# A change to a kernel

A Trainium2 kernel in raw Bass. Each change is traced through the code before it is run; then its result is given, and at the end why.

## The inputs

From the reference program:

~~~python
D_MODEL = 1024
BATCH = 1
SEQ = 256
DEPTH = 1
HEAD_DIM = 64
SWA_Q_HEADS = 8
SWA_KV_HEADS = 2
SWA_GROUP = SWA_Q_HEADS // SWA_KV_HEADS
WINDOW = 128
FOX_HEADS = 4
MLA_HEADS = 4
MLA_Q_RANK = 256
MLA_KV_RANK = 128
MLA_NOPE_DIM = 64
MLA_ROPE_DIM = 32
MLA_V_DIM = 64
ROPE_THETA = 10000.0
REL_BUCKETS = 32
REL_MAX_DIST = 128
D_FF = 2816
CONV_WIDTH = 3
Q_BLOCK = 128
EPS = 1e-6
NEG_INF = -1e30
SWA_WIDTH = SWA_Q_HEADS * HEAD_DIM
FOX_WIDTH = FOX_HEADS * HEAD_DIM
MLA_WIDTH = MLA_HEADS * MLA_V_DIM
MIX_WIDTH = SWA_WIDTH + FOX_WIDTH + MLA_WIDTH
SWA_COLS = (SWA_Q_HEADS + 2 * SWA_KV_HEADS) * HEAD_DIM
FOX_COLS = 3 * FOX_HEADS * HEAD_DIM + FOX_HEADS
MLA_COLS = MLA_Q_RANK + MLA_KV_RANK + MLA_ROPE_DIM
IN_COLS = SWA_COLS + FOX_COLS + MLA_COLS
MLA_QK_DIM = MLA_NOPE_DIM + MLA_ROPE_DIM
DEPTH_2 = 2
N_SB_HEADS = 8
N_MOBA_HEADS = 8
N_ATT_HEADS = N_SB_HEADS + N_MOBA_HEADS
ATT_W = N_ATT_HEADS * HEAD_DIM
SB_QBLOCK = 128
MOBA_BLOCK = 256
MOBA_TOPK = 3
NEG = -1e30
def setup_inputs(seed=0):
    out = dict(first_inputs(seed))
    for name, value in second_inputs(seed + 1).items():
        if name != "x":
            out[name + "_2"] = value
    return out
def setup_inputs(seed=0):
    import zlib
    import numpy as np
    out = dict(_drawn_inputs(seed))
    spreads = {}
    factors = {'swa_sinks': 3.27, 'conv_b': 2.961, 'ret_gn_2': 4.108}
    for name, (base, spread) in spreads.items():
        noise = np.random.default_rng([zlib.crc32(name.encode()), seed]).standard_normal(out[name].shape)
        drawn = base * np.exp(spread * noise) if base else spread * noise
        out[name] = __import__('jax').numpy.asarray(drawn.astype(out[name].dtype))
    for name, factor in factors.items():
        out[name] = (out[name] * factor).astype(out[name].dtype)
    return out
~~~

## The kernel

This version passes the check below. Parts that the changes do not touch are left out, as marked.

~~~python
import math
from contextlib import ExitStack
import concourse.bass as bass
import numpy as np
from concourse import mybir
F32 = mybir.dt.float32
F32R = mybir.dt.float32r
ACT = mybir.ActivationFunctionType
ALU = mybir.AluOpType
P = 128
S = 256
D = 1024
DT = D // P
FF = 2816
FT = FF // P
# ... lines 16 to 18 left out
NEG = -1e30
HD = 64
# ... lines 21 to 25 left out
RAW_SLOTS, SPLIT_SLOTS = 4, 2
# ... lines 27 to 34 left out
LAT0, LAT1, KA, QA0, ROWS0, ROWS1, MLA, QA1, QF, KF = range(10)
# ... lines 36 to 39 left out
EARLY_MIXED = 6
# ... lines 41 to 45 left out
        self.name, self.n, self.kt, self.nb, self.per_unit = name, n, kt, nb, per_unit
# ... lines 47 to 67 left out
def lay_out_phases():
    out, chunk, unit = {}, 0, 0
    for name, n, kt, nb, per in PHASES:
        ph = out[name] = Phase(name, n, kt, nb, per, chunk, unit)
        chunk, unit = chunk + n, unit + ph.units
    return out
PH = lay_out_phases()
ORDER = list(PH.values())
CHUNKS = sum(ph.n for ph in ORDER)
def phase_of(chunk):
    for ph in ORDER:
# ... lines 79 to 86 stand in the diff
    for at, steps_, f in ADA_STEPS:
        if at == name:
            return n + sum(f(i) for i in range(c))
        n += sum(f(i) for i in range(steps_))
def ada_here(name, c):
    return ADA_AT[name](c) if name in ADA_AT else 0
COLS = {}
# ... lines 94 to 101 left out
ARENA = 17152
# ... lines 103 to 109 stand in the diff
RET = [("q", 2048), ("k", 2048), ("v", 4096)] + TAB3 + [("inner", 1536), ("t", 2048), ("sq", 1024), ("g", 2048), ("rb", S)]
TAB1_AT = sum(n for _, n in ATT1[:ATT1.index(TAB1[0])])
TAB2_AT = sum(n for _, n in ATT2[:ATT2.index(TAB2[0])])
TAB3_AT = sum(n for _, n in RET[:RET.index(TAB3[0])])
class Step:
    def __init__(self, j, i=None):
        self.j, self.i = j, i
    def n(self, f):
        if self.i is None:
            return f(self.j)
        by = f(self.j + UNROLL) - f(self.j)
        return self.i * by + f(self.j) if by else f(self.j)
# ... lines 122 to 135 left out
PRE, LATENT, GROUP, GROUP_F, POST, FFNPRE, FFNPOST, L0, L0F, L1, L1F, FINAL = range(12)
# ... lines 137 to 140 left out
def norm_tiles(norm):
    return sum(NORM_GROUPS[norm])
def scaled_before(norm):
    return sum(norm_tiles(i) for i in range(norm))
def tiles_before(norm):
    return sum(norm_tiles(i) for i in SPLITS if i < norm)
def x_before(norm):
    return sum(norm_tiles(i) for i in RESIDUALS if i < norm)
def groups_before(norm):
    return sum(len(NORM_GROUPS[i]) for i in range(norm))
def gathered_before(norm):
    return sum(additions(i, n) for i in range(norm) for n in NORM_GROUPS[i])
def additions(norm, n):
    if norm in (PRE, GROUP, FFNPRE, L0):
        return 0
    return max(n - 1 - 3, 0)
def group_of(norm, k):
    at = 0
    for g, n in enumerate(NORM_GROUPS[norm]):
        if k < at + n:
            return g
        at += n
# ... lines 163 to 173 stand in the diff
    with ctx:
        def sb(name, n, dt=F32, parts=P):
            return ctx.enter_context(nc.sbuf_tensor(name, [parts, n], dt))
        def sem(name):
            return ctx.enter_context(nc.semaphore(name))
# ... lines 179 to 182 left out
        hid_hi, hid_lo = sb("hid_hi", FT * S, F32R), sb("hid_lo", FT * S, F32R)
        x = sb("x", DT * S)
        cols = sb("cols", NCOLS)
        ident, ones = sb("ident", P), sb("ones", S)
# ... lines 187 to 192 left out
        head_stat = sb("head_stat", 3 * 16)
        ret_stat, v_sums = sb("ret_stat", 2 * 32), sb("v_sums", 24)
        arena = sb("arena", ARENA)
        cond_silu = arena[:, ADA0 - D:ADA0]
        ada_raw = [arena[:, ADA0 + i * CHUNK:ADA0 + (i + 1) * CHUNK] for i in range(2)]
        def parts(table, end=ADA0 - D):
# ... lines 199 to 204 left out
        e0, a1, ff, a2, rt = parts(EARLY), parts(ATT1), parts(FFN), parts(ATT2), parts(RET, ARENA)
        a2["e"], a2["pT"] = arena[:, ADA0:ADA0 + 3072], arena[:, ADA0 + 3072:ADA0 + 3840]
# ... lines 207 to 212 stand in the diff
            return cols[0:rows, o + j:o + j + n]
# ... lines 214 to 224 stand in the diff
        raw_in = [sem(f"raw_in{i}") for i in range(RAW_SLOTS)]
# ... lines 226 to 231 left out
        ada_sum, ada_out, cond_in, cond_ready = (sem(n) for n in ("ada_sum", "ada_out", "cond_in", "cond_ready"))
        ones_filled, band_ps, band_ready = sem("ones_filled"), sem("band_ps"), sem("band_ready")
        sq_ready, ssum_ready, pre_added = sem("sq_ready"), sem("ssum_ready"), sem("pre_added")
# ... lines 235 to 239 left out
        rot_ready, rot_done, f_in, f_ln, f_ready = (sem(n) for n in (
            "rot_ready", "rot_done", "f_in", "f_ln", "f_ready"))
        scores, scores_read, exps, probs, trans, trans_out, pv, att_out, o_hi, o_tiles = (sem(n) for n in (
            "scores", "scores_read", "exps", "probs", "trans", "trans_out", "pv", "att_out", "o_hi", "o_tiles"))
# ... lines 244 to 251 left out
        def units_done(eng, unit):
            for b in range(2):
                n = (unit + 1 - b) // 2
                if n > 0:
                    eng.wait_ge(lin_free[b], n)
# ... lines 257 to 259 left out
        def leave(ins, unit):
            return ins.then_inc(lin_free[unit % 2], 1)
        def v3(ap, n):
            return ap.rearrange("p (a b) -> p a b", a=n)
# ... lines 264 to 267 left out
        hh, hl = h_hi[:, :], h_lo[:, :]
# ... lines 269 to 275 stand in the diff
            POST: (e0["y"], e0["sq"], e0["y"], lambda k: col("post", k), None, None, None),
            FFNPRE: (x[:, :], e0["sq"], e0["y"], lambda k: col("ffnpre", k), no_shift, hh, hl),
# ... lines 278 to 301 left out
        heads1 = [swa_head(n) for n in range(4)] + [mla_head(n) for n in range(4)] + [swa_head(n) for n in range(4, 8)] \
# ... lines 303 to 305 left out
        for n in range(8, 16):
            heads2.append(dict(parts=[(half(a2["q"], n // 2, n % 2), half(a2["k"], n // 2, n % 2))],
                               bias=(mask2[:, 0:P], mask2[:, P:384]), sink=None,
# ... lines 309 to 311 left out
        def three_of(ap, n):
            return ap[:, n % 3 * 384:(n % 3 + 1) * 384]
        def head_stats(n):
# ... lines 315 to 320 stand in the diff
        AT_DECAY = {11 + h: h for h in range(RET_H)}
# ... lines 322 to 340 left out
        block = ctx.enter_context(nc.Block())
        @block.sync
        def _(sp):
# ... lines 344 to 349 left out
            def load_ada(step, f):
                slot = f(step.j) % 2
                if f(step.j) >= 2:
                    sp.wait_ge(ada_out, step.n(lambda c: f(c) - 1))
                sp.dma_start(ada_raw[slot], dram["ada"][bass.ds(step.n(lambda c: f(c) * P), P), :]).then_inc(ada_in[slot], 16)
            def weights_of(ph):
                def load(step):
# ... lines 357 to 360 left out
                    src = dram[ph.name][bass.ds(step.n(lambda c: c * P), P), 0:n]
                    sp.dma_start(raw[slot][:, 0:n], src).then_inc(raw_in[slot], 16)
                return load
            def phase(ph):
# ... lines 365 to 375 stand in the diff
                        load(Step(c))
                        for m in range(ada_here(ph.name, c - 2) if c >= 2 else 0):
# ... lines 378 to 380 left out
            for ph in ORDER:
                if ph.name == "up":
                    sp.wait_ge(h_tiles, tiles_before(FFNPRE))
# ... lines 384 to 389 stand in the diff
                sp.wait_ge(x_tiles, x_before(FINAL) + k + DT // 2)
                cut = slice(k * S, (k + DT // 2) * S)
# ... lines 392 to 394 left out
        def _(pool):
# ... lines 396 to 428 left out
                        nc.gpsimd.tensor_tensor(rt["sq"][:, 0:512], rt["sq"][:, 0:512], rt["sq"][:, 512:1024], ALU.add)\
                            .then_inc(ret_added, 1)
                if i == FFNPRE:
                    steps(pool, PH["up"].n, 2, 1, hidden)
        @block.scalar
        def _(act):
            chain = [0]
            def link(ins):
                chain[0] += 1
                ins.then_inc(act_chain, 1)
                act.wait_ge(act_chain, chain[0])
# ... lines 440 to 478 left out
            nc.scalar.activation(busy[:, :], ones[:, :], ACT.Copy).then_inc(busy_ready, 1)
# ... lines 480 to 484 left out
            nc.scalar.activation(band, tra[0][0:8, 0:BAND], ACT.Copy).then_inc(band_ready, 1)
            warm_root(PRE)
# ... lines 487 to 492 stand in the diff
                act.wait_ge(scores_read, base + n + 1)
                if sink is not None:
                    nc.scalar.activation(hs[:, 6:8], hs[:, 2:4], ACT.Exp, bias=sink)
# ... lines 496 to 516 stand in the diff
                leave(nc.scalar.activation(to, bank[:, 0:to.shape[1]], ACT.Copy, scale=scale), UNIT_OF[c])
            qscale, mla_scale = HD ** -0.5, (HD + ROPE) ** -0.5
# ... lines 519 to 531 left out
            nc.scalar.activation(warm[:, LATENT:LATENT + 1], ones[:, 0:1], ACT.Exp)
# ... lines 533 to 553 stand in the diff
                else:
                    act.wait_ge(half_done, 2 * (MLA + 1))
# ... lines 556 to 558 left out
            hi(QA1, ahead=0)
# ... lines 560 to 605 stand in the diff
            hi(out0 + 3)
            hi(out0 + 4)
            def copy_units(ph, norm):
                per = ph.per_unit
                def leave_unit(step):
# ... lines 611 to 615 left out
                    nc.scalar.activation(NORM[norm][1][:, cut], bank, ACT.Square).then_inc(sq_ready, w // S)
# ... lines 617 to 640 left out
            hi(SPLIT_AHEAD[FFNPRE], ahead=1)
# ... lines 642 to 649 stand in the diff
                return cols[:, bass.ds(v, 1)]
# ... lines 651 to 872 left out
        def _(pe):
# ... lines 874 to 938 left out
            def keep_busy(n, bank=tra[1]):
                for _ in range(n):
                    nc.tensor.matmul(bank[:, 0:S], busy[:, 0:P], busy[:, :], start=True, stop=True)
            def sums(i, wait=0, bank=tra[1]):
                sq, k0, added = NORM[i][1], 0, gathered_before(i)
                keep_busy(wait, bank)
                for g, n in enumerate(NORM_GROUPS[i]):
# ... lines 946 to 948 left out
                    if i == PRE:
# ... lines 950 to 956 stand in the diff
                            ins = nc.tensor.matmul(sums_bank(i)[:, 2 * g + r:2 * g + r + 1], sq[:, k * S + r * P:k * S + r * P + P], ones[:, 0:1],
                                                   start=k == 0 and r == 0, stop=k0 + n == norm_tiles(i) and k == todo[-1] and r == 1,
                                                   skip_group_check=True)
                    k0 += n
                ins.then_inc(ssum_ready, 1)
# ... lines 962 to 968 left out
            def norm(i, wait=8, chain=14, tiles=8, bank=tra[1]):
                sums(i, wait, bank)
# ... lines 971 to 978 stand in the diff
            pe.wait_ge(onehot_in, 16)
            nc.tensor.matmul(tra[0][0:8, 0:BAND], col("rel", 0, 8, BUCKETS + 1), onehot, start=True, stop=True).then_inc(band_ps, 1)
            pe.wait_ge(ones_filled, 1)
            norm(PRE, 0, 8, 4)
            def score_head(n, base, head):
                out = sco[n % 2]
                if n >= 2:
                    pe.wait_ge(scores_read, base + n - 1)
                first, todo = True, []
                for q, k in head["parts"]:
                    todo.append((out[:, 0:P], q[:, 0:P], k[:, 0:P]))
                    todo.append((out[:, P:384], q[:, P:S], k))
                for m, (o, q, k) in enumerate(todo):
                    ins = nc.tensor.matmul(o, q, k, start=first, stop=m == len(todo) - 1, skip_group_check=True)
                    first = False
                ins.then_inc(scores, 1)
# ... lines 995 to 1002 left out
            def values(n, pT, v, pair):
                h = n % 2
                if pair >= 2 and h == 0:
                    if pair - 2 < PAIRS1:
                        pe.wait_ge(att_out, pair - 1)
                    else:
                        pe.wait_ge(o_tiles, pair - 1 - PAIRS1)
                o = att[pair % 2][HD * h:HD * h + HD, 0:S]
                nc.tensor.matmul(o, v(0), pT[:, 0:S], start=True, stop=False, skip_group_check=True)
                nc.tensor.matmul(o[:, P:S], v(1), pT[:, S:384], start=False, stop=True, skip_group_check=True)\
                    .then_inc(pv, 1)
# ... lines 1014 to 1024 left out
            def bank_free(unit):
                if unit >= 2:
                    pe.wait_ge(lin_free[unit % 2], unit // 2)
                return lin[unit % 2]
# ... lines 1029 to 1048 left out
            def value_rows(c, after):
                whi, wlo = weights(ph.chunk0 + c, Step(c), ph)
                for r in range(2):
# ... lines 1052 to 1054 left out
                    for k in range(4):
# ... lines 1056 to 1062 left out
                        ins = nc.tensor.matmul(out, h_lo[:, t:t + P], whi[:, w], start=False, stop=c == ROWS1 and k == 3,
                                               skip_group_check=True)
                        if r == 1 and k in (1, 3):
                            ins.then_inc(half_done, 1)
# ... lines 1067 to 1099 stand in the diff
            def rotate_keys():
# ... lines 1101 to 1112 stand in the diff
            def latent(unit, at, w0, tiles, width):
                for n, k in enumerate(tiles):
# ... lines 1115 to 1130 left out
            latent(1, 0, 2 * P, (0, 1), wide).then_inc(half_done, 1)
# ... lines 1132 to 1167 stand in the diff
            mixed = (hid_hi, hid_lo)
# ... lines 1169 to 1174 left out
            pe.wait_ge(scores_read, HEADS1)
# ... lines 1176 to 1179 left out
            for b in range(DT):
                if b == DT // 2:
                    second_half(ph, Step(4))
                for k in range(2):
# ... lines 1184 to 1187 left out
                    if k == 0 and b in (3, 7):
# ... lines 1189 to 1195 stand in the diff
                by_feature(ph, Step(0), (h_tiles, tiles_before(i)))
# ... lines 1197 to 1232 left out
                nc.tensor.matmul(att[r % 2][:, :], a2["perm"], rotated(r), start=True, stop=True).then_inc(rot_ready, 1)
# ... lines 1234 to 1293 left out
                        ins = nc.tensor.matmul(ssum[:, r:r + 1], rt["sq"][:, f * S + r * P:f * S + r * P + P], ones[:, 0:1],
                                               start=f == 0 and r == 0, stop=f == 1 and r == 1, skip_group_check=True)
# ... lines 1296 to 1324 left out
        def _(dve):
            chain = [0]
            def link(ins):
                chain[0] += 1
                ins.then_inc(dve_chain, 1)
                dve.wait_ge(dve_chain, chain[0])
            tt, stt, ts = nc.vector.tensor_tensor, nc.vector.scalar_tensor_tensor, nc.vector.tensor_scalar
            def lo(chunk, step=None, ph=None, ahead=None):
                if chunk >= CHUNKS or chunk in SPLIT_AHEAD.values() and ahead is None:
                    return
                of, c = phase_of(chunk)
                at = (lambda f: f(chunk)) if step is None else (lambda f: step.n(lambda c: f(ph.chunk0 + c + 1)))
                s = chunk % SPLIT_SLOTS
                for half, (a, b) in enumerate(of.halves(c)):
                    if ahead in (0, 1) and half != ahead:
                        continue
                    dve.wait_ge(hi_ready, at(lambda k: 2 * k + half + 1))
                    tt(w_lo[s][:, a:b], raw[chunk % RAW_SLOTS][:, a:b], w_hi[s][:, a:b].bitcast(F32), ALU.subtract)\
                        .then_inc(split_ready, 1)
# ... lines 1344 to 1412 left out
            def pieces(name, step):
                for m in range(ada_here(name, step.j)):
                    piece(step, lambda c, m=m: ada_before(name, c) + m)
# ... lines 1416 to 1423 left out
            dve.wait_ge(sq_ready, 8)
            link(tt(sq[:, 1024:1536], sq[:, 1024:1536], sq[:, 1536:2048], ALU.add))
            link(tt(sq[:, 0:512], sq[:, 0:512], sq[:, 1024:1536], ALU.add))
            tt(sq[:, 0:S], sq[:, 0:S], sq[:, S:2 * S], ALU.add).then_inc(pre_added, 1)
            norm_h(PRE, lambda: lo(0))
            def rotary(n, tile, cos, sin, nt):
                dve.wait_ge(rot_ready, n + 1)
                rot = ROT_BANK[n][:, 0:nt * S]
                link(tt(v3(tile, nt), v3(tile, nt), over(cos, nt), ALU.mult))
# ... lines 1433 to 1440 stand in the diff
                dve.wait_ge(scores, base + n + 1)
                if n >= 3:
                    dve.wait_ge(trans, base + n - 2)
                first = NEG * 3 if head["sink"] is None else head["sink"]
                nc.vector.tensor_tensor_reduce(s[:, 0:P], out[:, 0:P], head["bias"][0], 1.0, first, ALU.add, ALU.max, hs[:, 0:1])
                link(nc.vector.tensor_tensor_reduce(s[:, P:384], out[:, P:384], head["bias"][1], 1.0, first, ALU.add, ALU.max,
                                                    hs[:, 1:2]))
                ts(hs[:, 2:4], hs[:, 0:2], -1.0, None, ALU.mult).then_inc(scores_read, 1)
            def weigh_head(n, base, head, a):
                hs = head_stats(n)
                s = three_of(a["s"], n)
                dve.wait_ge(exps, base + n + 1)
                total = hs[:, 4:6]
                if head["sink"] is not None:
                    link(tt(hs[:, 8:10], hs[:, 4:6], hs[:, 6:8], ALU.add))
                    total = hs[:, 8:10]
                link(nc.vector.reciprocal(hs[:, 10:12], total))
                ts(s[:, 0:P], s[:, 0:P], hs[:, 10:11], None, ALU.mult)
                ts(s[:, P:384], s[:, P:384], hs[:, 11:12], None, ALU.mult).then_inc(probs, 1)
            def softmax_heads(heads, base, a, pair_out, after_first=None):
                score_head(0, base, heads[0], a)
                for n in range(len(heads)):
# ... lines 1463 to 1466 left out
                        pair_out((n - 3) // 2)
# ... lines 1468 to 1536 stand in the diff
            lo(out0 + 4)
# ... lines 1538 to 1541 left out
            dve.wait_ge(post_out, 4 - W_OUT_UNITS)
# ... lines 1543 to 1549 stand in the diff
                j = step.j - 1
                bank = lin[(ph.unit0 + j) % 2]
# ... lines 1552 to 1862 left out
    w_in = [blocks(m[:, :256]), blocks(np.concatenate([m[:, 256:384], np.tile(m[:, 384:416], (1, 4))], 1)),
            chunks(a[:, 512:640], P), blocks(a[:, order[:256]])]
# ... lines 1865 to 1872 left out
    mixed = np.concatenate([order, np.arange(768, 1024), np.arange(512, 768)])
# ... lines 1874 to 1884 left out
    at = [D * part + D // 2 * kind for kind in range(2) for part in range(2)]
    qkv = np.concatenate([i["att_w_qkv_2"][0][:, a:a + D // 2] for a in at] + [i["att_w_qkv_2"][0][:, 2 * D:]], 1)
# ... lines 1887 to 1899 left out
    turn = np.arange(P)[:, None] % 32
# ... lines 1901 to 1909 left out
        "sinks": np.tile(i["swa_sinks"][0][heads], (P, 1)),
# ... lines 1911 to 1914 left out
def program(nc, arrays):
    dram = {n: nc.dram_tensor(f"in_{n}", a.shape, F32, kind="ExternalInput").ap() for n, a in arrays.items()}
    dram["out"] = nc.dram_tensor("out_0", (P, DT * S), F32, kind="ExternalOutput").ap()
# ... lines 1918 to 1931 left out
~~~

## The check

Each version is built for the chip and then run in the instruction-level simulator with its race detector on. The run must end, and the outputs must be finite and agree with the reference within bounds. A version can fail by a data race, a semaphore race, a deadlock, NaN or inf, wrong values, a read of memory that it has not written, or a refusal by the build. The simulator fills memory that was never written with NaN and refuses most reads of bytes that still belong to an earlier tile.

## Change 1, to the kernel above

~~~diff
--- before.py
+++ after.py
@@ -79,8 +79,9 @@
         if chunk < ph.chunk0 + ph.n:
             return ph, chunk - ph.chunk0
 ADA_PIECES = 24
-ADA_STEPS = [("up", 22, lambda c: c % 2), ("down", 16, lambda c: int(c % 2 or c < 4)),
-             ("qkv", 12, lambda c: int(c < 5)), ("gu0", 22, lambda c: int(c % 2 or c == 0)), ("dn0", 16, lambda c: int(c % 2 or c < 4))]
+ADA_STEPS = [("w_in", 10, lambda c: int(c in (KA, QA0))), ("up", 22, lambda c: c % 2), ("down", 16, lambda c: c % 2),
+             ("qkv", 12, lambda c: int(c < 5)), ("att_o", 4, lambda c: int(c >= 2)),
+             ("gu0", 22, lambda c: int(c % 2 or c == 0)), ("dn0", 16, lambda c: c % 2)]
 ADA_AT = {name: f for name, _, f in ADA_STEPS}
 def ada_before(name, c):
     n = 0
@@ -103,7 +104,7 @@
 ADA0 = ARENA - 2 * CHUNK
 EARLY = [("y", 2048), ("sq", 2048)]
 ATT1 = [("qa", 1024), ("qf", 512), ("qn", 512), ("ka", 256), ("kf", 512), ("v", 2 * V_COLS), ("kn", 512), ("v_m", 512),
-        ("qr", 256), ("s", 1152), ("pT", 768), ("lat", 768), ("kr", 256), ("f_q", 256), ("f_k", 256), ("gate", 512),
+        ("qr", 256), ("s", 1536), ("pT", 768), ("lat", 768), ("kr", 256), ("f_q", 256), ("f_k", 256),
         ("bias", 2048)] + TAB1
 FFN = EARLY + [("u", 1024), ("g", 512), ("hid", 512)]
 ATT2 = [("q", 2048), ("k", 2048), ("v", 2048)] + TAB2 + [("z", 384 * 8), ("s", 1152)]
@@ -163,11 +164,6 @@
 HEADS1, HEADS2 = 16, 8
 SB_HEADS, STICK = 8, 4
 PAIR_TILE = [0, 1, 4, 5, 2, 3, 6, 7]
-SLOTS = [(0, None, None), (1, None, None), (2, 0, None), (3, 1, None), (None, 2, 0), (None, 3, 1),
-         (4, None, 2), (5, None, 3), (6, 4, None), (7, 5, 4), (8, 6, 5), (9, 7, 6), (10, 8, 7), (11, 9, 8), (None, 10, 9),
-         (12, 11, 10), (13, None, 11), (14, 12, None), (15, 13, 12), (None, 14, 13), (None, 15, 14), (None, None, 15)]
-SLOT_AT = {ROWS0: 0, ROWS1: 2, MLA: 4, QA1: 6, QF: 9, KF: 12}
-AFTER_W_IN = 15
 FILL = 3
 def build(nc, dram):
     ctx = ExitStack()
@@ -207,6 +203,7 @@
         a2["rot"] = diag[:, 0:2 * S]
         rt["rot"] = rt["t"][:, 0:2 * S]
         band, onehot = arena[0:8, 4096:4096 + BAND], arena[0:BUCKETS + 1, 4096 + BAND:4096 + 2 * BAND]
+        a1["gate"] = a1["lat"][:, 0:2 * S]
         a1["mixed"], a1["sq"] = arena[:, ADA0:ADA0 + DT * S], arena[:, ADA0 + DT * S:ADA0 + 2 * DT * S]
         def col(name, j, n=1, rows=P):
             o = COLS[name][0]
@@ -214,11 +211,11 @@
         psum = [ctx.enter_context(nc.psum_tensor(f"psum{i}", [P, 512], F32)) for i in range(8)]
         lin, sco, tra, att = psum[0:2], psum[2:4], psum[4:6], psum[6:8]
         ssum, rbc = sco[0][:, 0:6], sco[1][:, 0:S]
-        turned, side = tra
+        turned, side = tra, att[1]
         def sums_bank(i):
-            return {LATENT: side, GROUP: side, GROUP_F: turned, POST: side}[i][:, 0:6] if i in (LATENT, GROUP, GROUP_F, POST) else ssum
+            return {LATENT: side, GROUP: side, GROUP_F: turned[0], POST: side}[i][:, 0:6] if i in (LATENT, GROUP, GROUP_F, POST) else ssum
         def spread_bank(i, g):
-            return {LATENT: side, GROUP: side, GROUP_F: turned}[i][:, g * S:(g + 1) * S] if i in (LATENT, GROUP, GROUP_F) else rbc
+            return {LATENT: side, GROUP: side, GROUP_F: turned[0]}[i][:, g * S:(g + 1) * S] if i in (LATENT, GROUP, GROUP_F) else rbc
         x_in = [sem(f"x_in{i}") for i in range(2)]
         cols_in, tab1_in, tab2_in, tab3_in = (sem(n) for n in ("cols_in", "tab1_in", "tab2_in", "tab3_in"))
         onehot_in, ident_in, band_out, bias_in, y_out = sem("onehot_in"), sem("ident_in"), sem("band_out"), sem("bias_in"), sem("y_out")
@@ -269,7 +266,7 @@
         no_shift = lambda k: None
         NORM = {
             PRE: (x[:, :], e0["sq"], e0["y"], lambda k: col("pre", k), no_shift, hh, hl),
-            LATENT: (a1["lat"], a1["sq"], a1["lat"], lambda k: col("qlat", k) if k < 2 else col("kvlat", 0), no_shift, hid_hi, hid_lo),
+            LATENT: (a1["lat"], a1["s"], a1["lat"], lambda k: col("qlat", k) if k < 2 else col("kvlat", 0), no_shift, hid_hi, hid_lo),
             GROUP: (a1["mixed"], a1["sq"], a1["mixed"], lambda k: col("group", k), no_shift, hid_hi, hid_lo),
             GROUP_F: (a1["mixed"][:, EARLY_MIXED * S:], a1["sq"][:, EARLY_MIXED * S:], a1["mixed"][:, EARLY_MIXED * S:],
                       lambda k: col("group", EARLY_MIXED + k), no_shift, hid_hi[:, EARLY_MIXED * S:], hid_lo[:, EARLY_MIXED * S:]),
@@ -315,6 +312,11 @@
             return head_stat[:, 16 * (n % 3):16 * (n % 3) + 16]
         def two(ap, n):
             return ap[:, n % 2 * 384:(n % 2 + 1) * 384]
+        def pair_of(ap, p):
+            return ap[:, p % 2 * 768:(p % 2 + 1) * 768]
+        def pair_stats(p, what):
+            o = 24 * (p % 2) + 4 * ("max", "neg", "sum", "sink", "total", "part").index(what)
+            return head_stat[:, o:o + 4]
         def ret_head(first):
             return lambda c: (c - first) // 2 if c >= first and (c - first) % 2 == 0 and c < first + 2 * RET_H else None
         AT_SCORES = {10 + h: h for h in range(RET_H)}
@@ -365,11 +367,11 @@
                 load = weights_of(ph)
                 def one(step):
                     load(step)
-                    if ph.name == "w_in" and step.j == 3:
+                    if ph.name == "w_in" and step.j == 1:
                         sp.dma_start(cond_silu, dram["cond"]).then_inc(cond_in, 16)
                     if ph.name == "w_in" and step.j == 2:
                         sp.dma_start(arena[:, TAB1_AT:TAB1_AT + dram["tab1"].shape[1]], dram["tab1"]).then_inc(tab1_in, 16)
-                    for m in range(ada_here(ph.name, step.j)):
+                    for m in range(ada_here(ph.name, step.j) if ph.name != "att_o" else 0):
                         load_ada(step, lambda c, m=m: ada_before(ph.name, c) + m)
                 if ph.name == "qkv":
                     for c in range(ph.n):
@@ -384,6 +386,9 @@
                     sp.dma_start(arena[:, TAB2_AT:TAB2_AT + dram["tab2"].shape[1]], dram["tab2"]).then_inc(tab2_in, 16)
                 if ph.name == "gu0":
                     sp.wait_ge(o_tiles, 8)
+                    for c in range(PH["att_o"].n):
+                        for m in range(ada_here("att_o", c)):
+                            load_ada(Step(c), lambda c, m=m: ada_before("att_o", c) + m)
                     sp.dma_start(arena[:, TAB3_AT:TAB3_AT + dram["tab3"].shape[1]], dram["tab3"]).then_inc(tab3_in, 16)
                 phase(ph)
             for k in (0, DT // 2):
@@ -487,6 +492,8 @@
             hi(0)
             root(PRE)
             round_h(PRE)
+            act.wait_ge(cond_in, 16)
+            nc.scalar.activation(cond_silu, cond_silu, ACT.Silu).then_inc(cond_ready, 1)
             def exp_head(n, base, a, sink):
                 hs = head_stats(n)
                 s = three_of(a["s"], n)
@@ -496,21 +503,27 @@
                 nc.scalar.activation(s[:, 0:P], s[:, 0:P], ACT.Exp, bias=hs[:, 2:3], accum_out=hs[:, 4:5])
                 nc.scalar.activation(s[:, P:384], s[:, P:384], ACT.Exp, bias=hs[:, 3:4], accum_out=hs[:, 5:6])\
                     .then_inc(exps, 1)
-            def copy_turned(n):
-                act.wait_ge(trans, n + 1)
-                if n >= 2:
-                    act.wait_ge(pv, n - 1)
-                nc.scalar.activation(two(a1["pT"], n), turned[:, 0:384], ACT.Copy).then_inc(trans_out, 1)
-            def slot(i):
-                score, turn, value = SLOTS[i]
-                if turn is not None:
-                    copy_turned(turn)
-                if score is not None:
-                    exp_head(score, 0, a1, heads1[score]["sink"])
-                if value is not None and value % 2:
-                    act.wait_ge(att_out, value // 2 + 1)
-                    k = PAIR_TILE[value // 2] * S
-                    nc.scalar.activation(a1["sq"][:, k:k + S], a1["mixed"][:, k:k + S], ACT.Square).then_inc(sq_ready, 1)
+            def exp_pair(p):
+                for h in range(2):
+                    n = 2 * p + h
+                    neg, sums_, sinks = (pair_stats(p, w)[:, 2 * h:2 * h + 2] for w in ("neg", "sum", "sink"))
+                    s = pair_of(a1["s"], p)[:, 384 * h:384 * h + 384]
+                    act.wait_ge(scores_read, n + 1)
+                    if heads1[n]["sink"] is not None:
+                        nc.scalar.activation(sinks, neg, ACT.Exp, bias=heads1[n]["sink"])
+                    nc.scalar.activation(s[:, 0:P], s[:, 0:P], ACT.Exp, bias=neg[:, 0:1], accum_out=sums_[:, 0:1])
+                    nc.scalar.activation(s[:, P:384], s[:, P:384], ACT.Exp, bias=neg[:, 1:2], accum_out=sums_[:, 1:2])\
+                        .then_inc(exps, 1)
+            def copy_pair(p):
+                for h in range(2):
+                    act.wait_ge(trans, 2 * p + h + 1)
+                    if p and h == 0:
+                        act.wait_ge(pv, 2 * p)
+                    nc.scalar.activation(a1["pT"][:, 384 * h:384 * h + 384], turned[h][:, 0:384], ACT.Copy).then_inc(trans_out, 1)
+            def square_pair(p):
+                act.wait_ge(att_out, p + 1)
+                k = PAIR_TILE[p] * S
+                nc.scalar.activation(a1["sq"][:, k:k + S], a1["mixed"][:, k:k + S], ACT.Square).then_inc(sq_ready, 1)
             def leave_features(c, to, scale=1.0):
                 act.wait_ge(half_done, 2 * (c + 1))
                 bank = lin[UNIT_OF[c] % 2]
@@ -533,21 +546,20 @@
             round_h(LATENT)
             leave_features(QA0, a1["qa"][:, 0:512], qscale)
             hi(ROWS1, ahead=0)
-            slot(0)
+            exp_pair(0)
             hi(ROWS1, ahead=1)
-            slot(1)
             def leave_rows(r):
                 to = a1["gate"][:, S + r * P:S + r * P + P].rearrange("p (a b) -> p a b", a=4)
                 nc.scalar.activation(to, lin[r][:, 384:V_COLS].unsqueeze(2).to_broadcast([P, 4, 32]), ACT.Copy)
                 leave(nc.scalar.activation(v_rows1[:, r, :], lin[r][:, 0:V_COLS], ACT.Copy), UNIT_OF[ROWS0] + r)
             hi(MLA, ahead=0)
-            slot(2)
+            exp_pair(1)
             hi(MLA, ahead=1)
             act.wait_ge(v_rows, 1)
             leave_rows(0)
             act.wait_ge(half_done, 2 * (ROWS1 + 1))
             leave_rows(1)
-            slot(3)
+            copy_pair(0)
             def leave_latent(u, *todo):
                 if u < MLA_UNITS - 1:
                     act.wait_ge(mla_units, u + 1)
@@ -560,46 +572,51 @@
             act.wait_ge(band_out, 16)
             leave_latent(0, (a1["qn"], 0, 512, mla_scale))
             leave_latent(1, (a1["qr"], 0, 256, mla_scale), (a1["kn"][:, 0:256], 256, 512, 1.0))
-            slot(4)
             leave_latent(2, (a1["kn"][:, 256:512], 0, 256, 1.0), (a1["v_m"][:, 0:256], 256, 512, 1.0))
             hi(QA1, ahead=1)
             leave_latent(3, (a1["v_m"][:, 256:512], 0, 256, 1.0))
-            slot(5)
+            copy_pair(1)
+            square_pair(0)
             hi(QF, ahead=0)
-            slot(6)
+            exp_pair(2)
+            square_pair(1)
             hi(QF, ahead=1)
-            slot(7)
             g, a = a1["gate"][:, 0:S], a1["gate"][:, S:2 * S]
             act.wait_ge(gate_turned, 1)
             link(nc.scalar.activation(g, side[:, 0:S], ACT.Identity, bias=col("fbias", 0)))
-            nc.scalar.activation(a, g, ACT.Abs).then_inc(f_in, 1)
-            slot(8)
+            link(nc.scalar.activation(a, g, ACT.Abs))
+            nc.scalar.activation(a, a, ACT.Exp, scale=-1.0).then_inc(f_in, 1)
             leave_features(QA1, a1["qa"][:, 512:1024], qscale)
             hi(KF, ahead=0)
-            slot(9)
+            exp_pair(3)
+            copy_pair(2)
+            hi(KF, ahead=1)
             act.wait_ge(f_in, 1)
-            link(nc.scalar.activation(a, a, ACT.Exp, scale=-1.0))
             nc.scalar.activation(a, a, ACT.Ln, bias=ones[:, 0:1]).then_inc(f_ln, 1)
-            hi(KF, ahead=1)
-            slot(10)
-            slot(11)
+            square_pair(2)
+            exp_pair(4)
+            copy_pair(3)
             leave_features(QF, a1["qf"], qscale)
             out0 = PH["w_out"].chunk0
-            hi(out0, ahead=0)
-            slot(12)
-            hi(out0, ahead=1)
-            slot(13)
+            hi(out0)
+            square_pair(3)
+            exp_pair(5)
+            copy_pair(4)
             leave_features(KF, a1["kf"])
-            slot(14)
-            hi(out0 + 1)
-            for i in range(AFTER_W_IN, 19):
-                slot(i)
+            square_pair(4)
+            copy_pair(5)
+            exp_pair(6)
+            hi(out0 + 1, ahead=0)
+            square_pair(5)
+            exp_pair(7)
+            copy_pair(6)
             warm_root(GROUP)
-            slot(19)
+            hi(out0 + 1, ahead=1)
             root(GROUP)
-            slot(20)
-            slot(21)
+            square_pair(6)
+            copy_pair(7)
             round_h(GROUP)
+            square_pair(7)
             hi(out0 + 2)
             root(GROUP_F)
             round_h(GROUP_F)
@@ -642,8 +659,6 @@
             square_residual(FFNPRE, POST)
             root(FFNPRE)
             round_h(FFNPRE)
-            act.wait_ge(cond_in, 16)
-            nc.scalar.activation(cond_silu, cond_silu, ACT.Silu).then_inc(cond_ready, 1)
             ph = PH["up"]
             cw, cb = COLS["conv_w"][0], COLS["conv_b"][0]
             def at_col(v):
@@ -950,7 +965,7 @@
                         todo = [0]
                         pe.wait_ge(pre_added, 1)
                     for k in todo:
-                        pe.wait_ge(sq_ready, scaled_before(i) + (norm_tiles(i) if i == GROUP else k + 1))
+                        pe.wait_ge(sq_ready, scaled_before(i) + k + 1)
                         if gathered and k == k0:
                             pe.wait_ge(sq_added, added)
                         for r in range(2):
@@ -971,8 +986,8 @@
                 keep_busy(chain, bank)
                 spread(i)
                 keep_busy(tiles, bank)
-            def rotate(n, perm, src, width=S):
-                return nc.tensor.matmul(tra[n % 2][:, 0:width], perm, src, start=True, stop=True)
+            def rotate(bank, perm, src):
+                return nc.tensor.matmul(bank[:, 0:S], perm, src, start=True, stop=True)
             pe.wait_ge(busy_ready, 1)
             keep_busy(16)
             pe.wait_ge(cols_in, 16)
@@ -1067,33 +1082,49 @@
                         elif r == 0 and k == 3 and c == ROWS1:
                             ins.then_inc(v_rows, 1)
                     after[r]()
-            def turn1(n):
-                s = three_of(a1["s"], n)
-                pe.wait_ge(probs, n + 1)
-                if n:
-                    pe.wait_ge(trans_out, n)
-                for m in range(3):
-                    ins = nc.tensor.transpose(turned[:, m * P:(m + 1) * P], s[:, m * P:(m + 1) * P], ident[:, :])
-                ins.then_inc(trans, 1)
-            def slot(i):
-                score, turn, value = SLOTS[i]
-                if score is not None:
-                    score_head(score, 0, heads1[score])
-                if turn is not None:
-                    if i >= AFTER_W_IN:
-                        keep_busy(FILL, lin[1])
-                    turn1(turn)
-                if value is not None:
-                    if i >= AFTER_W_IN:
-                        keep_busy(FILL, lin[1])
-                    pe.wait_ge(trans_out, value + 1)
-                    values(value, two(a1["pT"], value), heads1[value]["v"], value // 2)
-            def at_slot(i, *before):
-                def run():
-                    for f in before:
-                        f()
-                    slot(i)
-                return run
+            def score_pair(p):
+                if p:
+                    pe.wait_ge(scores_read, 2 * p)
+                ways = [[(out, q, k) for q, k in heads1[2 * p + h]["parts"] for out, q, k in (
+                    (sco[h][:, P:384], q[:, P:S], k), (sco[h][:, 0:P], q[:, 0:P], k[:, 0:P]))] for h in range(2)]
+                last = len(ways[0]) - 1
+                for m in range(last + 1):
+                    for h in range(2):
+                        out, q, k = ways[h][m]
+                        ins = nc.tensor.matmul(out, q, k, start=m == 0, stop=m == last, skip_group_check=True)
+                        if m == last:
+                            ins.then_inc(scores, 1)
+            def turn_pair(p):
+                pe.wait_ge(probs, 2 * p + 2)
+                if p:
+                    pe.wait_ge(trans_out, 2 * p)
+                for h in range(2):
+                    for m in range(3):
+                        at = 384 * h + P * m
+                        ins = nc.tensor.transpose(turned[h][:, m * P:(m + 1) * P], pair_of(a1["s"], p)[:, at:at + P], ident[:, :])
+                    ins.then_inc(trans, 1)
+            def value_pair(p):
+                if p:
+                    pe.wait_ge(att_out, p)
+                pe.wait_ge(trans_out, 2 * p + 2)
+                for kt in range(2):
+                    for h in range(2):
+                        v, pT = heads1[2 * p + h]["v"](kt), a1["pT"][:, 384 * h:384 * h + 384]
+                        o = att[0][HD * h:HD * h + HD, 0:S]
+                        if kt == 0:
+                            nc.tensor.matmul(o, v, pT[:, 0:S], start=True, stop=False, skip_group_check=True)
+                        else:
+                            ins = nc.tensor.matmul(o[:, P:S], v, pT[:, S:384], start=False, stop=True, skip_group_check=True)
+                ins.then_inc(pv, 2)
+            def sum_pair(p):
+                k = PAIR_TILE[p]
+                pe.wait_ge(sq_ready, scaled_before(GROUP) + p + 1)
+                for r in range(2):
+                    g = 2 * group_of(GROUP, k) + r
+                    ins = nc.tensor.matmul(side[:, g:g + 1], a1["sq"][:, k * S + r * P:k * S + r * P + P], ones[:, 0:1],
+                                           start=p == 0 and r == 0, stop=p == EARLY_MIXED - 1 and r == 1, skip_group_check=True)
+                if p == EARLY_MIXED - 1:
+                    ins.then_inc(ssum_ready, 1)
             ph = PH["w_in"]
             features(ph, LAT0, bank_free(0), 2, DT, first_tiles=(h_tiles, 0))
             features(ph, LAT1, bank_free(1), 2, DT)
@@ -1101,12 +1132,18 @@
                 pe.wait_ge(band_ready, 1)
                 pe.wait_ge(tab1_in, 16)
                 units_done(pe, 2)
-                rotate(0, a1["perm"], a1["kr"]).then_inc(rot_ready, 1)
+                rotate(tra[0], a1["perm"], a1["kr"]).then_inc(rot_ready, 1)
             features(ph, KA, bank_free(2), 1, DT, hooks={4: rotate_keys})
             sums(LATENT)
             features(ph, QA0, bank_free(3), 2, DT, hooks={11: lambda: spread(LATENT)})
-            value_rows(ROWS0, (at_slot(0, lambda: units_done(pe, 4)), at_slot(1)))
-            value_rows(ROWS1, (at_slot(2, lambda: pe.wait_ge(rot_done, 1)), at_slot(3)))
+            def first_scores():
+                units_done(pe, 4)
+                score_pair(0)
+            def second_scores():
+                pe.wait_ge(rot_done, 1)
+                score_pair(1)
+            value_rows(ROWS0, (first_scores, lambda: None))
+            value_rows(ROWS1, (second_scores, lambda: turn_pair(0)))
             whi, wlo = weights(MLA, Step(MLA), ph)
             pe.wait_ge(h_tiles, tiles_before(GROUP))
             up, wide = 2 * 384, 384
@@ -1132,36 +1169,58 @@
             second_half(ph, Step(MLA))
             latent(1, 1, up, (2,), P).then_inc(mla_units, 1)
             units_done(pe, 6)
-            slot(4)
+            value_pair(0)
             bank_free(8)
             latent(2, 0, up + P, (2,), P)
             latent_v(2, 1, 0).then_inc(mla_units, 1)
             bank_free(9)
             latent_v(3, 0, 1).then_inc(half_done, 1)
             units_done(pe, 8)
-            rotate(1, a1["perm"], a1["qr"]).then_inc(rot_ready, 1)
-            slot(5)
-            def rotated_all():
+            rotate(side, a1["perm"], a1["qr"]).then_inc(rot_ready, 1)
+            turn_pair(1)
+            def latent_scores():
                 units_done(pe, 10)
                 pe.wait_ge(rot_done, 2)
+                score_pair(2)
+                value_pair(1)
             def turn_gates():
                 for r in range(2):
                     ins = nc.tensor.matmul(side[:, r * P:(r + 1) * P], a1["gate"][:, S + r * P:S + r * P + P], ident[:, :],
                                            start=True, stop=True)
                 ins.then_inc(gate_turned, 1)
-            features(ph, QA1, bank_free(10), 2, DT, hooks={5: at_slot(6, rotated_all), 10: at_slot(7, turn_gates)})
-            slot(8)
-            features(ph, QF, bank_free(11), 2, DT, hooks={5: at_slot(9), 10: at_slot(10, lambda: units_done(pe, 11))})
-            slot(11)
-            features(ph, KF, bank_free(12), 2, DT, hooks={5: at_slot(12), 10: at_slot(13)})
-            slot(14)
+            def scores_and_turn(p, unit=0):
+                def run():
+                    units_done(pe, unit)
+                    score_pair(p)
+                    turn_pair(p - 1)
+                return run
+            def values_and_sums(p, *tiles):
+                def run():
+                    value_pair(p)
+                    for t in tiles:
+                        sum_pair(t)
+                return run
+            features(ph, QA1, bank_free(10), 2, DT, hooks={5: latent_scores, 11: turn_gates})
+            features(ph, QF, bank_free(11), 2, DT, hooks={2: scores_and_turn(3), 9: values_and_sums(2), 13: scores_and_turn(4, 11)})
+            pe.wait_ge(f_in, 1)
+            features(ph, KF, bank_free(12), 2, DT, hooks={3: values_and_sums(3, 0, 1, 2), 8: scores_and_turn(5), 15: values_and_sums(4, 3)})
             units_done(pe, 13)
             pe.wait_ge(f_ready, 1)
-            for i in range(AFTER_W_IN, 19):
-                slot(i)
-            sums(GROUP)
-            for i in range(19, len(SLOTS)):
-                slot(i)
+            score_pair(6)
+            sum_pair(4)
+            turn_pair(5)
+            keep_busy(2 * FILL, lin[1])
+            value_pair(5)
+            score_pair(7)
+            keep_busy(2 * FILL, lin[1])
+            sum_pair(5)
+            turn_pair(6)
+            keep_busy(2 * FILL, lin[1])
+            value_pair(6)
+            keep_busy(2 * FILL, lin[1])
+            turn_pair(7)
+            keep_busy(2 * FILL, lin[1])
+            value_pair(7)
             keep_busy(FILL, lin[1])
             spread(GROUP)
             ph = PH["w_out"]
@@ -1189,7 +1248,7 @@
                         ins.then_inc(half_done, 1)
                 if b % 2:
                     ins.then_inc(post_done, 1)
-            norm(POST, bank=turned)
+            norm(POST, bank=turned[1])
             norm(FFNPRE, 16)
             def up_phase(name, i):
                 ph = PH[name]
@@ -1433,8 +1492,8 @@
                 tmp = ROT_TMP[n]
                 link(tt(v3(tmp, nt), v3(rot, nt), over(sin, nt), ALU.mult))
                 tt(tile, tile, tmp, ALU.add).then_inc(rot_done, 1)
-            ROT_BANK = tra + att + att
-            ROT_TMP = [a1["gate"][:, 0:S]] * 2 + [a2["rot"]] * 4
+            ROT_BANK = [tra[0], side] + att + att
+            ROT_TMP = [a1["f_q"], a1["f_k"]] + [a2["rot"]] * 4
             def score_head(n, base, head, a):
                 hs = head_stats(n)
                 s, out = three_of(a["s"], n), sco[n % 2]
@@ -1468,69 +1527,95 @@
                     if n == 0 and after_first:
                         after_first()
                 pair_out(len(heads) // 2 - 1)
-            def pair_to_mixed(j):
-                dve.wait_ge(pv, 2 * j + 2)
-                k = PAIR_TILE[j] * S
-                nc.vector.tensor_copy(a1["mixed"][:, k:k + S], att[j % 2][:, 0:S]).then_inc(att_out, 1)
-            def slot(i):
-                score, _, value = SLOTS[i]
-                if score is not None:
-                    score_head(score, 0, heads1[score], a1)
-                if value is not None and value % 2:
-                    pair_to_mixed(value // 2)
-                if i and SLOTS[i - 1][0] is not None:
-                    weigh_head(SLOTS[i - 1][0], 0, heads1[SLOTS[i - 1][0]], a1)
+            def score_pair(p):
+                for h in range(2):
+                    n = 2 * p + h
+                    head, top = heads1[n], pair_stats(p, "max")[:, 2 * h:2 * h + 2]
+                    s = pair_of(a1["s"], p)[:, 384 * h:384 * h + 384]
+                    dve.wait_ge(scores, n + 1)
+                    if p >= 2:
+                        dve.wait_ge(trans, 2 * (p - 2) + h + 1)
+                    first = NEG * 3 if head["sink"] is None else head["sink"]
+                    nc.vector.tensor_tensor_reduce(s[:, 0:P], sco[h][:, 0:P], head["bias"][0], 1.0, first, ALU.add, ALU.max, top[:, 0:1])
+                    link(nc.vector.tensor_tensor_reduce(s[:, P:384], sco[h][:, P:384], head["bias"][1], 1.0, first, ALU.add, ALU.max,
+                                                        top[:, 1:2]))
+                    ts(pair_stats(p, "neg")[:, 2 * h:2 * h + 2], top, -1.0, None, ALU.mult).then_inc(scores_read, 1)
+            def weigh_pair(p):
+                dve.wait_ge(exps, 2 * p + 2)
+                total, part = pair_stats(p, "sum"), pair_stats(p, "part")
+                if heads1[2 * p]["sink"] is not None:
+                    total = pair_stats(p, "total")
+                    link(tt(total, pair_stats(p, "sum"), pair_stats(p, "sink"), ALU.add))
+                link(nc.vector.reciprocal(part, total))
+                s = v3(pair_of(a1["s"], p), 2)
+                for at, block in ((slice(0, P), 0), (slice(P, 384), 1)):
+                    parts_ = part[:, block:4:2].unsqueeze(2).to_broadcast([P, 2, at.stop - at.start])
+                    ins = tt(s[:, :, at], s[:, :, at], parts_, ALU.mult)
+                ins.then_inc(probs, 2)
+            def pair_to_mixed(p):
+                dve.wait_ge(pv, 2 * p + 2)
+                k = PAIR_TILE[p] * S
+                nc.vector.tensor_copy(a1["mixed"][:, k:k + S], att[0][:, 0:S]).then_inc(att_out, 1)
             lo(LAT1)
             lo(KA)
+            dve.wait_ge(cond_ready, 1)
+            pieces("w_in", Step(KA))
             lo(QA0)
             dve.wait_ge(tab1_in, 16)
             rotary(0, a1["kr"], a1["cos"], a1["sin"], 1)
             rstd(LATENT)
+            pieces("w_in", Step(QA0))
             lo(ROWS0)
             tiles_of(LATENT)
             dve.wait_ge(bias_in, 16)
             lo(ROWS1, ahead=0)
-            slot(0)
+            score_pair(0)
             lo(ROWS1, ahead=1)
-            slot(1)
+            weigh_pair(0)
             lo(MLA, ahead=0)
-            slot(2)
+            score_pair(1)
             lo(MLA, ahead=1)
-            slot(3)
+            weigh_pair(1)
             lo(QA1, ahead=0)
-            slot(4)
+            pair_to_mixed(0)
             lo(QA1, ahead=1)
             rotary(1, a1["qr"], a1["cos"], a1["sin"], 1)
-            slot(5)
             lo(QF, ahead=0)
-            slot(6)
+            score_pair(2)
+            pair_to_mixed(1)
             lo(QF, ahead=1)
-            slot(7)
-            slot(8)
+            weigh_pair(2)
             lo(KF, ahead=0)
-            slot(9)
+            score_pair(3)
             lo(KF, ahead=1)
-            slot(10)
+            weigh_pair(3)
+            pair_to_mixed(2)
             g, a = a1["gate"][:, 0:S], a1["gate"][:, S:2 * S]
             dve.wait_ge(f_ln, 1)
             link(stt(a, g, 0.0, a, ALU.min, ALU.subtract))
             link(nc.vector.tensor_tensor_scan(g, ones[:, :], a, 0.0, ALU.mult, ALU.add))
             ts(a1["f_q"], g, col("fsel", 0), col("fsel", 1), ALU.mult, ALU.add)
             ts(a1["f_k"], g, col("fsel", 2), col("fsel", 3), ALU.mult, ALU.add).then_inc(f_ready, 1)
-            slot(11)
+            score_pair(4)
             out0 = PH["w_out"].chunk0
             lo(out0, ahead=0)
-            slot(12)
+            weigh_pair(4)
+            pair_to_mixed(3)
             lo(out0, ahead=1)
-            slot(13)
-            slot(14)
-            lo(out0 + 1)
-            for i in range(AFTER_W_IN, 20):
-                slot(i)
+            score_pair(5)
+            pair_to_mixed(4)
+            weigh_pair(5)
+            score_pair(6)
+            lo(out0 + 1, ahead=0)
+            pair_to_mixed(5)
+            weigh_pair(6)
+            score_pair(7)
+            lo(out0 + 1, ahead=1)
             rstd(GROUP)
-            slot(20)
-            slot(21)
+            weigh_pair(7)
+            pair_to_mixed(6)
             tiles_of(GROUP)
+            pair_to_mixed(7)
             lo(out0 + 2)
             norm_h(GROUP_F)
             lo(out0 + 3)
@@ -1543,7 +1628,6 @@
             norm_residual(POST)
             lo(SPLIT_AHEAD[FFNPRE], ahead=1)
             norm_h(FFNPRE)
-            dve.wait_ge(cond_ready, 1)
             ph = PH["up"]
             cw = COLS["conv_w"][0]
             def taps(step):
~~~

### Trace

1. Hunks in order.
   - `ADA_STEPS` gains w_in and att_o and thins down and dn0.
   - ATT1: `s` 1152→1536, and `gate` (512) leaves and becomes `lat[:, 0:512]`.
   - `SLOTS` goes. `side` is now att[1], and `turned` is the pair tra[0:2].
   - LATENT squares move to `a1["s"]`. New `pair_of` and `pair_stats` views.
   - SP: cond at step 1; att_o pieces load after `o_tiles` 8.
   - ACT, PE and DVE: pair routines, Silu early, f_in after Exp.
   - PE: `sum_pair` replaces `sums(GROUP)`.
   - DVE: `ROT_BANK`, `ROT_TMP`, w_in pieces.

2. Ada counts. Before: 11 + 10 + 5 + 12 + 10 = 48. After: 2 + 11 + 8 + 5 + 2 + 12 + 8 = 48, twice `ADA_PIECES`. By the end of qkv both have 26. Pieces 0 and 1 use slots 0 and 1 with no wait; piece 2 waits `ada_out` 1. Over an unroll of 4, `c % 2` adds two, which keeps slot parity; the value of UNROLL is not printed.

3. Arena. ATT1 changes by +384 − 512 = −128 columns, so it cannot overflow its old end. `pair_of` spans 2·768 = 1536. `pair_stats` spans 24·1 + 20 + 4 = 48, the size of `head_stat`.

4. Do w_in pieces collide with `mixed` and `sq` at ADA0? DVE runs both pieces before `tiles_of(LATENT)`, and its first write to `mixed` is `pair_to_mixed(0)` later. ACT squares wait on `att_out`. LATENT squares no longer live there. The bodies of `piece` and of the ACT latent squares are left out, so whether another engine joins in cannot be read. Silu waits `cond_in`, and DVE waits `cond_ready` before the first piece.

5. Squares in `a1["s"]`: PE reads them in `sums(LATENT)`. DVE first overwrites `s` after `scores` 1, which PE raises later. Ordered. The onehot operand was read by PE before norm(PRE), ahead of any latent feature.

6. `gate` inside `lat`: `leave_rows(0)` writes lat[:, 256:384] after `exp_pair(1)`, hence after `scores_read` 4. DVE raises that after `tiles_of(LATENT)` in its own FIFO. The Trainium skill states in its PSUM page that VectorE and ScalarE queues are strict FIFO. Closed.

7. Bank `side` = att[1], in order up to the GROUP sums: LATENT sums and spread, rotated `qr`, turned gates, GROUP sums.
   - The rotate follows the `h_tiles` wait, so LATENT readers are finished.
   - `turn_gates` follows `rot_done` 2 in `latent_scores`.
   - Could `sum_pair(0)` clobber the gates while ACT reads them? `pe.wait_ge(f_in, 1)` stands before KF, and f_in comes from the Exp after the linked Identity read. Closed.

8. Accumulation. In `score_pair` the first matmul into sco[h] starts at columns 128:384. The next writes 0:128 without start, onto cleared bits, so it overwrites. MLA's second parts then add. In `value_pair` the two heads lie in partitions 0:64 and 64:128 of att[0]; by the PSUM page of the Trainium skill a start clears only the quadrants written, so head 1's start leaves head 0's bits. In `sum_pair` the one start is p=0, r=0; each other group's first write finds clear bits. PAIR_TILE gives tiles 0,1,4,5,2,3, all six early ones, and `ssum_ready` rises once.

9. First trips. PE: after ROWS0 row 0, `units_done(4)` covers units 0 to 3, then `scores` reaches 2. DVE raises `scores_read` to 2, ACT `exps` to 2, DVE `probs` to 2. ROWS1 row 0 needs both halves split: ACT does half 1 after `exp_pair(0)`, DVE after `score_pair(0)`. `score_pair(1)` waits `scores_read` 2, `turn_pair(0)` waits `probs` 2. `copy_pair(0)` gets `trans` 2 and gives `trans_out` 2, and `value_pair(0)` gives `pv` 2. No cycle.

10. Middle trip.
    - QA1 hook 5: `trans_out` 4 comes from `copy_pair(1)`, needing only `trans` 4 and `pv` 2.
    - QF hook 2: `turn_pair(2)` wants `probs` 6; DVE's `weigh_pair(2)` precedes its `lo(KF, ahead=0)`.
    - QF hook 9: `trans_out` 6 comes after `exp_pair(3)`, whose `scores_read` 8 follows `lo(KF, 0)`, whose hi half precedes `exp_pair(3)`.
    - QF hook 13: `units_done(11)` is met by QA1's leave, which ACT does before `exp_pair(3)`.
    - KF hook 3: `trans_out` 8 follows `exp_pair(4)`, whose `scores` 10 came at hook 13; DVE passes `f_ln` because ACT's Ln precedes that exp.
    - KF hook 15: `trans_out` 10 comes from `copy_pair(4)`, placed before `leave_features(KF)`. No cycle.

11. Last trips. `score_pair(6)` has `units_done(13)` (units 0 to 12) and `f_ready`. `turn_pair(5)` wants `probs` 12. `sum_pair(5)` wants the sixth square, given after `pair_to_mixed(5)`. ACT reaches `root(GROUP)` after `copy_pair(6)`, and DVE's `rstd(GROUP)` precedes `weigh_pair(7)`, which gives `probs` 16. `value_pair(7)` wants `att_out` 7 and `trans_out` 16, both available before `spread(GROUP)`. DVE then runs `tiles_of(GROUP)` and `pair_to_mixed(7)`; ACT's eighth square follows `round_h(GROUP)`. It ends.

12. Reuse of stats and tiles. DVE alternates score p, weigh p; `weigh_pair(p)` waits `exps` 2p+2 before `score_pair(p+2)` reuses the stats. `s` reuse waits `trans` 2(p−2)+h+1. `pT` reuse waits `pv` 2p. att[0] waits `att_out` p. Broadcast `part[:, block:4:2]` picks columns block and 2+block, matching 2h+block. Reciprocal and maxima are linked before use. Totals remain 16 for scores, probs, trans and pv, so layer-two bases hold.

13. `turned` as a list: a left-out user indexing it as a tile would break the build; each printed use is updated. GROUP_F uses tra[0], free after `trans_out` 16. POST sums use att[1] while fillers use tra[1]. The w_out bank list is left out; `scores_read` HEADS1 before it points to sco.

14. att_o pieces load after `o_tiles` 8, so att_o's DMA cannot meet live `e` or `pT`. Their DVE use must sit in generic left-out code. SP issues them without needing any att_o result, so no cycle shows.

15. Weighing: the riskiest new access is GROUP sums into the bank ACT reads for gates, closed by `pe.wait_ge(f_in, 1)`. The remaining doubt is in left-out bodies (`piece`, latent squares, att_o on DVE). No printed line yields a fault, so a pass is forecast.

Verdict before the run: it passes the check (chance of passing: 82 in 100).

### Result

The version passed the check. It also gave the right result on a Trainium2 chip.

## Why change 1 passed

A near version deadlocked:

~~~text
DeadlockException: Deadlock detected!
simulate(): machine quiescent with 26 timeline(s) still parked — deadlock:
  Core 0: PE waits for DVE, DVE waits for PE.
  The program has branches, so an instruction said to be still to come may never run.
  Core 0: PE is stuck at I-5321 (Matmult, kernel.py:1016): probs (Sem158) is 10 and must be >= 17. DVE I-9870 (TensorScalarPtr, kernel.py:1518) would add 1, but comes 8 instructions after I-9861, wh
~~~

From that version to this one:

~~~diff
--- before.py
+++ after.py
@@ -1096,5 +1096,5 @@
                             ins.then_inc(scores, 1)
             def turn_pair(p):
-                pe.wait_ge(probs, p + 1)
+                pe.wait_ge(probs, 2 * p + 2)
                 if p:
                     pe.wait_ge(trans_out, 2 * p)
@@ -1552,5 +1552,5 @@
                     parts_ = part[:, block:4:2].unsqueeze(2).to_broadcast([P, 2, at.stop - at.start])
                     ins = tt(s[:, :, at], s[:, :, at], parts_, ALU.mult)
-                ins.then_inc(probs, 1)
+                ins.then_inc(probs, 2)
             def pair_to_mixed(p):
                 dve.wait_ge(pv, 2 * p + 2)
~~~

The easiest place to break was the running count of `probs`. No clear of it is printed. The printed per-head waits on `scores` and `exps` use a base plus `n + 1`; the later wait on `probs` is left out, but the message gives its target as 17, which is 16 + 0 + 1. The per-head code added 1 in each `weigh_head`, so the 16 heads of `HEADS1` left 16. `weigh_pair` runs only 8 times, so it must add 2: `ins.then_inc(probs, 2)`, matched by `pe.wait_ge(probs, 2 * p + 2)`. Totals stay at 16, and the first later head's wait for 17 means its own weighing.

The near version added 1 and waited `p + 1`. The eight pairs agreed with each other but left `probs` at 8. The message shows PE at a matmul needing at least 17 while the value is 10. That fits 8 plus two later `weigh_head` increments. The next increment sits on a DVE instruction behind a parked one. The message is cut before its wait; likely it stands in `score_head` at n = 3, whose `dve.wait_ge(scores, base + n + 1)` needs `scores` 20 from matmuls PE has not issued. That the pairs leave 8 comes from the code; that the later wait assumes 16, and the cycle, come from the message.

`pv` keeps its total likewise through `ins.then_inc(pv, 2)`; `scores`, `exps`, `trans` and `trans_out` add 1 per head.

The trace in hindsight. The forecast was right. Step 12 decided it: "Totals remain 16 for scores, probs, trans and pv, so layer-two bases hold" names the property the near version broke, though in one line and without the arithmetic of 8 pairs times 2. Steps 9 to 11 used the right `probs` targets: 2, 6, 12 and 16.



Steps 4, 13 and 14 rested partly on left-out lines: the body of `piece`, the latent squares, the users of `turned`, and the att_o pieces on DVE. The simulator pass settles those doubts for the checker, with no race, refusal or deadlock; the separate chip run gave the right result.

To carry over. When per-head steps are merged into pairs, multiply each semaphore's new increment by its new trip count and compare the total with the base that later waits assume; waits that agree inside the merged loop do not show that the later ones can be met.
